# A change to a kernel

A Trainium2 kernel in raw Bass. Each change is traced through the code before it is run; then its result is given, and at the end why.

## The inputs

From the reference program:

~~~python
D_MODEL = 2048
BATCH = 1
SEQ = 256
DEPTH = 1
GRID_W = 64
CTX_LEN = 256
MIX_W = D_MODEL
GDN_W = MIX_W // 2
HYENA_W = MIX_W - GDN_W
GDN_HEADS = 8
GDN_HEAD_DIM = GDN_W // GDN_HEADS
GDN_CONV = 5
GDN_CHUNK = 64
HYENA_CONV = 3
HYENA_EMB = 33
HYENA_FILTER_W = 64
HYENA_DECAY_TARGET = 1e-2
HYENA_FAST_PCT = 0.3
HYENA_SLOW_PCT = 1.5
D_FF = ((8 * D_MODEL // 3 + 255) // 256) * 256
EPS = 1e-6
COL_K = 0
COL_V = COL_K + GDN_W
COL_Q = COL_V + GDN_W
COL_BETA = COL_Q + GDN_W
COL_Z = COL_BETA + 4 * GDN_HEADS
COL_HY = COL_Z + GDN_W
IN_COLS = COL_HY + 3 * HYENA_W
kernel_name = "hybrid_gdn_hyena_prefix_dit_block"
~~~

The reference program's inputs, by name, type and shape:

~~~text
x: float32 [1, 256, 2048]
c: float32 [1, 2048]
ctx: float32 [1, 256, 2048]
c_ctx: float32 [2048]
w_mod: float32 [1, 2048, 12288]
b_mod: float32 [1, 12288]
norm_pre_mix: float32 [1, 2048]
norm_post_mix: float32 [1, 2048]
norm_pre_ffn: float32 [1, 2048]
norm_post_ffn: float32 [1, 2048]
w_in: float32 [1, 2048, 7200]
conv_qkv: float32 [1, 5, 3072]
a_log: float32 [1, 2, 8]
dt_bias: float32 [1, 2, 8]
gdn_norm: float32 [1, 128]
conv_hy: float32 [1, 3, 3072]
conv_hy_b: float32 [1, 3072]
filt_w1: float32 [1, 33, 64]
filt_b1: float32 [1, 64]
filt_freq1: float32 [1, 64]
filt_w2: float32 [1, 64, 64]
filt_b2: float32 [1, 64]
filt_freq2: float32 [1, 64]
filt_w3: float32 [1, 64, 64]
filt_b3: float32 [1, 64]
filt_freq3: float32 [1, 64]
filt_w4: float32 [1, 64, 2048]
hyena_bias: float32 [1, 1024]
w_out: float32 [1, 2048, 2048]
w_gate: float32 [1, 2048, 5632]
w_up: float32 [1, 2048, 5632]
w_down: float32 [1, 5632, 2048]
~~~

## The kernel

This version passes the check below. Parts that the changes do not touch are left out, as marked.

~~~python
from contextlib import ExitStack
import numpy as np
import concourse.bass as bass
from concourse import mybir
F32 = mybir.dt.float32
F32R = mybir.dt.float32r
BF16 = mybir.dt.bfloat16
I32 = mybir.dt.int32
ALU = mybir.AluOpType
ACT = mybir.ActivationFunctionType
P = 128
D = 2048
KT_N = D // P
SEQ = 256
TOK = 512
CH = 128
NCHUNK = TOK // CH
HEADS = 8
# ... lines 19 to 22 left out
EPS = 1e-6
# ... lines 24 to 29 left out
TILE = 2048
ORDER = ((2, 3, 0, 1), (3, 2, 1, 0))
# ... lines 32 to 39 left out
class Stream:
# ... lines 41 to 54 left out
    def free(self, slots, p, i, j):
# ... lines 56 to 59 left out
        return None if g is None else self.tile(p, i, j) - g + 1
# ... lines 61 to 65 left out
    def at(self, t):
        p = next(p for p in reversed(list(self.phases.values())) if t >= p.base)
        return p, (t - p.base) // p.n, (t - p.base) % p.n
# ... lines 69 to 83 left out
        before = sum(1 for t in range(p.base) if self.raw[t] == s)
# ... lines 85 to 99 left out
    C, S = np.cos(t * w), np.sin(t * w)
# ... lines 101 to 114 left out
def build(nc, A, out):
    ctx = ExitStack()
    with ctx:
        base0 = (nc.sbuf_base + 63) // 64 * 64
        KB = 1024
        def at(name, kb, shape, dt=F32):
            return nc.alloc_sbuf_tensor_at(name, shape, dt, offset=base0 + int(kb * KB))
        def sem(name):
            return ctx.enter_context(nc.semaphore(name))
# ... lines 124 to 134 left out
        modc = at("mod", 128, [P, 2, 96])
        bmod = at("bmod", 128.75, [P, 96])
# ... lines 137 to 141 left out
        hv = [at(f"head_vectors{u}", kb, [P, 7 * NCHUNK * 2]) for u, kb in enumerate((131, 205.0625))]
# ... lines 143 to 167 left out
        att, bS, vt = ([at(f"{n}{d}", G0_ + 34 + 2 * q + d, [P, 2, P]) for d in range(2)] for q, n in enumerate(("attn", "S", "v_new")))
        vs = [at(f"v_scaled{d}", G0_ + 40 + 0.5 * d, [P, P]) for d in range(2)]
        oraw = at("o_raw", G0_ + 41, [P, 2, P])
        strict = at("strict_squares", 204.0625, [P, 2, P])
# ... lines 172 to 197 stand in the diff
        dft = at("dft", 80, [P, 4, 2, SEQ])
        pp = [[at(f"prod{part}{f}", kb, [P, HY_CH]) for f, kb in enumerate(kbs)]
              for part, kbs in enumerate(((162.0625, 166.0625), (170.0625, 179.0625)))]
# ... lines 201 to 215 left out
        uh = at("ff_up", 122, [P, 2, SEQ])
# ... lines 217 to 221 left out
        G = [ctx.enter_context(nc.psum_tensor(f"g{i}", [P, 512], F32)) for i in range(6)]
        O = [ctx.enter_context(nc.psum_tensor(f"o{i}", [P, 512], F32)) for i in range(2)]
        GA = Phase("gates", 1, 1, [2], [1])
        H0, Hf = Phase("head0", 3, 1, [0, 1, 0]), Phase("heads_first", 6, 1, [1, 0] * 3, [1, 0] * 3)
        H = Phase("heads", 12, 3, [1, 0] * 6, [1, 0] * 6, joined=True)
        HT = Phase("heads_tail", 11, 1, [1, 0] * 5 + [1], [1, 0] * 5 + [1])
        W0, W = Phase("out0", 2, 1), Phase("out", 2, 7)
# ... lines 229 to 242 left out
        kri_d = nc.dram_tensor("k_re_im_spilled", (P, KT_N, SEQ), F32, kind="Internal").ap()
        size = lambda p: DNK * P if p is DN else TILE
        landed = [sem(f"raw_landed{s}") for s in range(RAW_SLOTS)]
# ... lines 246 to 256 stand in the diff
        evac, taps_done, tanh_st, silu_done = sem("head_tile_out"), sem("conv_taps_done"), sem("conv_tanh"), sem("silu_done")
        z_tanh, zs_done, uh_t, uh_out = sem("z_tanh"), sem("z_silu_done"), sem("uh_transposed"), sem("uh_out")
        inv_pe, inv_act, inv_dve = sem("inverse_pe"), sem("inverse_act"), sem("inverse_dve")
        beta_rows, att_done = sem("beta_rows"), sem("attention_done")
        scan_pe, scan_act, scan_dve = ([sem(f"scan_{n}_{m}") for m in "fb"] for n in ("pe", "act", "dve"))
        o_pe, o_act, o_dve = sem("o_pe"), sem("o_act"), sem("o_dve")
        filt_in, filt_in2, fl_pe, fl_act, fl_dve = (sem("filter_mlp_in"), sem("filter_in"), sem("filter_pe"), sem("filter_act"),
                                                    sem("filter_dve"))
        kri_out, kri_in, dft_in = sem("k_re_im_stored"), sem("k_re_im_back"), sem("dft_back")
        hy_u, hy_p, hy_b, hy_y = sem("hyena_transformed"), sem("hyena_products"), sem("hyena_back"), sem("hyena_out")
        y_hi, y_lo, mix_hi, mix_lo = sem("hyena_hi"), sem("hyena_lo"), sem("mix_hi_ready"), sem("mix_lo_ready")
        wo_free, wo_sq, wo_sum, post1 = sem("out_bank_free"), sem("out_sq"), sem("out_sq_used"), sem("res_done")
        s2_sq, s2_sum, h2_f, h2_hi, h2_lo = sem("res_sq"), sem("res_sq_used"), sem("h2_f32"), sem("h2_hi"), sem("h2_lo")
        ff_half, ff_gate = sem("ff_half_out"), sem("ff_gate_summed")
# ... lines 271 to 293 left out
        def w_sp(e, d, h, name):
            wait_step(e, scan_pe[d], "sp", h, name)
# ... lines 296 to 301 left out
        def w_ov(e, h, name):
            wait_step(e, o_dve, "ov", h, name)
        HEAD_TILES, TAIL_TILES = "kvqzxh", "zxh" + "y" * HEADS
# ... lines 305 to 311 stand in the diff
            s = piece_slot(u, k)
            return 16 * (PAIR_USES[s] * pairs + sum(piece_slot(0, q) == s for q in range(16)) * u
# ... lines 314 to 324 left out
        IDN, TRI, ONES = sq[:, 0], (sq[:, 1], sq[:, 2]), sq[:, 3]
        hvv = [t[:].rearrange("p (t c d) -> p t c d", t=7, c=NCHUNK) for t in hv]
        BETA, HALF_BETA, EG, NEG_BETA_EG, E_REM, E_LAST, BETA_GAP = range(7)
        X, Y, Z, F, OO = G[0], G[1], G[2], (G[3], G[4]), G[5]
# ... lines 329 to 336 left out
        def newton(e, y, x, t):
            e.tensor_scalar(y.bitcast(I32), x.bitcast(I32), -0.5, float(0x5F3759DF), ALU.mult, ALU.add)
            e.drain()
            for _ in range(3):
                e.tensor_tensor(t, y, y, ALU.mult)
                e.drain()
                e.scalar_tensor_tensor(out=t, in0=t, scalar=-0.5, in1=x, op0=ALU.mult, op1=ALU.mult)
                e.drain()
                last = e.scalar_tensor_tensor(out=y, in0=t, scalar=1.5, in1=y, op0=ALU.add, op1=ALU.mult)
                e.drain()
            return last
# ... lines 348 to 373 left out
        def mod_column_sum(pe, n, sums, bank):
            pe.wait_ge(mtile_done, n)
            for b in range(4 * len(sums)):
                last = pe.matmul(bank[:, SEQ + b:SEQ + b + 1], sums[b // 4][:, b % 4 * P:(b % 4 + 1) * P], ONES[:, 0:1],
                                 start=True, stop=True)
            last.then_inc(macc_used, 1)
# ... lines 380 to 478 left out
        def head_piece(pe, p, i, j, kind, k0, k1):
            n, b = TOK if kind in "kv" else SEQ, O[p.split[j]]
            if k0 == 0:
                tile_ready(pe, p, i, j)
                wait_count(pe, evac, tile_number(p, i, j) - 1)
            for k in range(k0, k1):
                last = mm3(pe, b[:, :n], p.split[j], k, hh[:, k, :n], hl[:, k, :n], k == 0, k == KT_N - 1)
            if k1 == KT_N:
                last.then_inc(w_used, 1)
        def filter_mlp_pe(pe, l):
            if l:
                pe.wait_ge(fl_act, l)
# ... lines 491 to 493 left out
            pe.matmul(G[3][0:FW, 0:SEQ], w, x, start=True, stop=True).then_inc(fl_pe, 1)
        def filter_taps_pe(pe, s):
            t, n = s // 4, s % 4
            if s == 0:
                pe.wait_ge(fl_act, 3)
                pe.wait_ge(filt_in2, 16 * 4)
            if s >= 3:
# ... lines 501 to 516 stand in the diff
                w_iv(pe, HEADS - 1, "Z")
                pe.wait_ge(dft_in, 16)
            if q >= 2:
                pe.wait_ge(hy_p, q - 1)
            if q == 6:
                pe.wait_ge(uh_out, HEADS)
# ... lines 523 to 527 left out
        def hyena_back(pe, c):
# ... lines 529 to 531 left out
            for s in range(2):
                for q in range(4):
                    part, f = q // 2, q % 2
# ... lines 535 to 551 left out
        def gates_pe(pe, slot):
            if slot == 1:
                pe.wait_ge(gates_dve, 2)
                for c in range(NCHUNK):
                    last = pe.transpose(G[0][:, c * 64:c * 64 + 48], gb[0:48, 0, c * P:(c + 1) * P], IDN[0:48, 0:48])
                last.then_inc(gates_t, 1)
            elif slot == 3:
                pe.wait_ge(gates_dve, 3)
                for d in range(2):
                    pe.matmul(G[1][:, d * 32:(d + 1) * 32], TRI[d], gt[:, :, 8 * d:8 * d + 8], start=True, stop=True)
                pe.matmul(G[2][:, 0:64], ONES, gt[:, :, :], start=True, stop=True).then_inc(gates_t, 1)
        def head_pe(pe, p, i, j0, g, u):
            def pr(n):
                t, q = (n // 8, n % 8) if n < 16 else (2 + (n - 16) // 4, (n - 16) % 4)
                w = 2 if n < 16 else 4
                head_piece(pe, p, i, j0 + t, HEAD_TILES[t], w * q, w * q + w)
            def inv(step):
                inverse_pe(pe, g, u, step)
            def scan(step):
                if not (isinstance(g, int) and g == 0):
                    scan_pe_(pe, g - 1, 1 - u, step)
            def uh():
# ... lines 574 to 584 stand in the diff
            inv("U3"); pr(16); pr(17); pr(18); pr(19); inv("Y4"); pr(20); pr(21); pr(22); pr(23); inv("UT4"); inv("U4")
            pr(24); inv("Y5"); pr(25); pr(26); inv("UT5"); pr(27); inv("U5"); pr(28); inv("Y6"); pr(29); pr(30); pr(31)
            mod(); inv("UT6")
        def tail_pe(pe):
            g, u = HEADS - 1, 1
            def pr(n):
                if n < 44:
                    head_piece(pe, HT, 0, n // 4, TAIL_TILES[n // 4], 4 * (n % 4), 4 * (n % 4) + 4)
                else:
                    first_out_piece(pe, n // 4 - 11, n % 4)
            def inv(step):
                inverse_pe(pe, g, u, step)
            def scan(step):
                scan_pe_(pe, g - 1, 1 - u, step)
            def scan2(step):
                scan_pe_(pe, g, u, step)
            def uh():
                uh_pe(pe, g - 1, taps_count(g - 1, 5))
# ... lines 603 to 619 left out
        def _(pe):
            def chunk(m, *between):
                for j in range(4):
                    t = 4 * m + j
                    pe.wait_ge(mod_landed[t % 6], 16 * (t // 6 + 1))
                    if j == 0 and m >= 2:
                        pe.wait_ge(rows_out, m - 1)
                    for kk in range(4):
                        last = pe.matmul(O[m % 2][32 * kk:32 * kk + 32, :], cpad[:, 4 * j + kk],
                                         mraw[t % 6][:, kk * 512:(kk + 1) * 512], start=(j == 0), stop=(j == 3))
                    last.then_inc(mod_used, 1)
                    if j == 1 and m:
                        rows_to_columns(m - 1)
                    if j < len(between):
                        between[j]()
            def rows_to_columns(m):
                pe.wait_ge(rows_out, m + 1)
                if m:
                    pe.wait_ge(mod_cols, m)
                for b in range(4):
                    last = pe.matmul(G[1][:, b * 2:(b + 1) * 2], rows[:, b * P:(b + 1) * P], sel[:], start=True, stop=True)
                last.then_inc(rows_t, 1)
            def gates_part(i):
                for k in range(4 * i, 4 * i + 4):
# ... lines 644 to 679 stand in the diff
                head_pe(pe, H, i, 6, 2 * i + 2, 0)
            tail_pe(pe)
# ... lines 682 to 689 left out
            def sum_squares(m, u, first, last=False):
                pe.wait_ge(wo_sq, m + 1)
                pe.matmul(G[0][:, :SEQ], ONES, osq[:, u], start=first, stop=last).then_inc(wo_sum, 1)
# ... lines 693 to 779 left out
        def scan_act_(act, h, u, step):
# ... lines 781 to 787 left out
            for d in BOTH:
                w_sp(act, d, h, f"z{n}")
                if n < 3:
                    act.activation(vs[d][:], F[d][:, at_chunk(0)], ACT.Copy,
                                   scale=hvv[u][:, E_REM, ORDER[d][n], d:d + 1]).then_inc(scan_act[d], 1)
                if n >= 2:
                    act.copy(vt[d][:, 1], F[d][:, at_chunk(0)]).then_inc(scan_act[d], 1)
        def uh_act(act, h):
            act.wait_ge(uh_t, h + 1)
            act.copy(utok[:, :, bass.ds(h * P, P)], OO[:, 2 * P:4 * P].rearrange("p (t n) -> p t n", t=2)).then_inc(uh_out, 1)
        def filter_sin(act, l):
# ... lines 799 to 807 stand in the diff
            act.dma_start(sq[:], A["c_sq"]).then_inc(c_in, 16)
            act.wait_ge(c_in, 32)
            act.activation(cvec[:, 1], cvec[:, 0], ACT.Tanh, scale=0.5).then_inc(cs_act, 1)
            for k in range(0, KT_N, 4):
                act.dma_start(xc[:, k:k + 4], A["xc_t"][:, k:k + 4]).then_inc(x_in, 16)
            def rows_evac(m):
                act.wait_ge(mod_used, 4 * m + 4)
                if m:
                    act.wait_ge(rows_t, m)
                act.copy(rows[:], O[m % 2][:, :]).then_inc(rows_out, 1)
            def h_part(i):
                act.wait_ge(scal_ready, i + 1)
                for k in range(4 * i, 4 * i + 4):
                    act.activation(xc[:, k, 0:SEQ], xc[:, k, 0:SEQ], ACT.Identity, bias=modc[:, 0, k:k + 1],
                                   scale=scal[:, 0, 0, k:k + 1])
                act.drain()
# ... lines 824 to 851 stand in the diff
            rows_evac(7)
            split_hi(act, GA, 0, 0)
            h_part(3)
            split_hi(act, H0, 0, 0)
# ... lines 856 to 885 left out
            def evac_hy(p, i, j, taps_before, dst, middle, bias):
# ... lines 887 to 890 left out
                act.activation(dst, o, ACT.Identity, scale=middle, bias=bias).then_inc(evac, 1)
            def conv_tanh(h, t):
# ... lines 893 to 895 left out
                act.activation(th[:, 0:n], silu[t][:], ACT.Tanh, scale=0.5).then_inc(tanh_st, 1)
            def gates_act2():
                act.wait_ge(gates_dve, 4)
                act.activation(tabs[:, 4:6], tabs[:, 4:6], ACT.Exp)
# ... lines 900 to 910 stand in the diff
                def mc():
                    act.drain()
                    act.copy(mct[:].unsqueeze(1), taps[:, bass.ds(g + 1, 1), 2:15:5])
                    act.copy(hmct[:, 0:3].unsqueeze(1), hytaps[:, bass.ds(g, 1), 1:9:3])
                    act.copy(hmct[:, 3:6].unsqueeze(1), hybias[:, bass.ds(g, 1), :])
# ... lines 916 to 933 left out
                def inv(step):
                    inverse_act(act, g, u, step)
                def scan(step):
                    if not (isinstance(g, int) and g == 0):
                        scan_act_(act, g - 1, 1 - u, step)
# ... lines 939 to 942 left out
            def tail_act():
# ... lines 944 to 965 left out
                def inv(step):
                    inverse_act(act, g, u, step)
                def scan(step):
                    scan_act_(act, g - 1, 1 - u, step)
                def scan2(step):
                    scan_act_(act, g, u, step)
                def mh_(h0, h1):
                    w_ov(act, h1 - 1, "mix")
                    tile_done(act, HT, 0, HT.n - 1)
                    act.copy(mh[:, h0:h1], mixf[:, h0:h1]).then_inc(mix_hi, 1)
                def yh(c):
                    tile_done(act, HT, 0, HT.n - 1)
                    act.wait_ge(hy_y, c + 1)
                    act.copy(mh[:, 8 + 2 * c:10 + 2 * c], x0[:, 2 * c:2 * c + 2]).then_inc(y_hi, 1)
                inv("lf"); scan("vs0"); inv("be"); inv("vt"); scan("vs1"); uhc(); inv("sq"); inv("e2"); re(0); scan("vs2")
                inv("e1"); inv("qn"); inv("kT"); inv("qT"); inv("qe"); ev(0); re(1); scan("vn3"); scan("os"); ev(1)
                inv("Y1"); re(2); inv("Y2"); ev(2); inv("Y3"); re(3); inv("Y4"); tz(); ev(3); inv("Y5"); re(4); inv("Y6")
                uhc2(); scan2("vs0"); ev(4); re(5); scan2("vs1"); ev(5); re(6); ev(6); scan2("vs2"); re(7); ev(7); re(8)
                scan2("vn3"); ev(8); scan2("os"); ev(9); re(9); yh(0); yh(1); mh_(0, 7); ev(10); re(10); mh_(7, 8); yh(2)
# ... lines 985 to 990 stand in the diff
            tail_act()
            act.sem_inc(wo_free, 2)
            def out_act(p, i, m0):
                for j in range(2):
# ... lines 995 to 999 left out
                    act.activation(osq[:, j], O[j][:, :SEQ], ACT.Square).then_inc(wo_sq, 1)
# ... lines 1001 to 1049 left out
        mulv, addv, subv = ALU.mult, ALU.add, ALU.subtract
# ... lines 1051 to 1065 left out
        def head_pieces(v, pairs, u, k0, k1):
            for k in range(k0, k1):
                v.drain()
                v.wait_ge(mpiece_landed[piece_slot(u, k)], piece_landed(pairs, u, k))
                mod_piece(v, k, mpiece_h[piece_slot(u, k)][:], macc_h[:])
# ... lines 1071 to 1081 left out
        def modulation(v, n, chunks, count, bank):
            v.wait_ge(macc_used, count)
            w = 4 * chunks
            v.tensor_tensor(modc[:, 0, bass.ds(4 * n + 32, w)], bank[:, SEQ:SEQ + w], bmod[:, bass.ds(4 * n + 32, w)], addv)
# ... lines 1086 to 1201 left out
        def filter_taps_dve(v, s):
            t, n = s // 4, s % 4
            v.wait_ge(fl_pe, 4 + s)
            v.tensor_tensor(filt[:, t, n * 512:(n + 1) * 512], G[3 + s % 3][:, :], win[:, t, (n % 2) * 512:(n % 2 + 1) * 512],
                            mulv).then_inc(fl_dve, 1)
        def filter_sums_dve(v):
            v.drain()
            v.tensor_tensor(filt[0:1, 0, 0:HY_CH], filt[0:1, 0, 0:HY_CH], hb0[:], addv)
            v.memset(filt[0:1, 0, HY_CH:], 0.0)
            v.drain()
            for t in range(2):
                v.tensor_tensor(ab[:, 0, t], filt[:, t, 0:HY_CH], filt[:, t, HY_CH:], addv)
                last = v.tensor_tensor(ab[:, 1, t], filt[:, t, HY_CH:], filt[:, t, 0:HY_CH], subv)
            last.then_inc(fl_dve, 1)
        @block.vector
        def _(v):
# ... lines 1218 to 1229 left out
            def mod_columns(m):
                c0 = 4 * (m // 2) + 16 * (m % 2)
                v.wait_ge(rows_t, m + 1)
                v.tensor_tensor(modc[:, :, c0:c0 + 4], G[1][:, 0:8].rearrange("p (b q) -> p q b", q=2),
                                bmod[:, c0:c0 + 4].unsqueeze(1).broadcast_to([P, 2, 4]), addv).then_inc(mod_cols, 1)
            def h_scales(i):
# ... lines 1236 to 1241 left out
                for k in range(4 * i, 4 * i + 4):
                    v.tensor_scalar(xc[:, k, SEQ:TOK], xc[:, k, SEQ:TOK], scal[:, 1, 0, k:k + 1], modc[:, 1, k:k + 1],
                                    mulv, addv).then_inc(hx_ready, 1)
            def h_rest(i):
                for k in range(4 * i, 4 * i + 4):
                    v.wait_ge(h_hi, k + 1)
# ... lines 1248 to 1273 stand in the diff
            mod_columns(5)
            h_scales(2)
            mod_columns(6)
            h_rest(2)
            mod_columns(7)
# ... lines 1279 to 1283 left out
            v.memset(gb[0:48], 0.0).then_inc(gates_dve, 1)
# ... lines 1285 to 1312 left out
            def gates_dve2(slot):
                if slot == 1:
                    v.wait_ge(gates_t, 1)
                    g0 = G[0][:, 0:256].rearrange("p (c n) -> p c n", c=NCHUNK)
                    v.tensor_copy(gt[:], g0[:, :, 32:48]).then_inc(gates_dve, 1)
                    v.tensor_copy(tabs[:, BETA], g0[:, :, 0:16])
                elif slot == 3:
                    v.wait_ge(gates_t, 2)
                    v.tensor_copy(tabs[:, EG].rearrange("p c (d h) -> p d c h", d=2),
                                  G[1][:, 0:64].rearrange("p (d c h) -> p d c h", d=2, c=NCHUNK))
                    v.drain()
                    gl = G[2][:, 0:64].rearrange("p (c n) -> p c n", c=NCHUNK)
                    v.tensor_tensor(tabs[:, E_REM], gl, tabs[:, EG], subv)
                    v.tensor_copy(tabs[:, E_LAST], gl).then_inc(gates_dve, 1)
                elif slot == 5:
                    v.wait_ge(gates_act, 2)
                    v.scalar_tensor_tensor(out=tabs[:, NEG_BETA_EG], in0=tabs[:, NEG_BETA_EG], scalar=-1.0, in1=tabs[:, BETA],
                                           op0=mulv, op1=mulv)
                    v.tensor_scalar(tabs[:, HALF_BETA], tabs[:, BETA], 0.5, None, mulv)
# ... lines 1332 to 1349 stand in the diff
                def cc():
                    v.drain()
                    v.tensor_copy(ct[:].unsqueeze(1), taps[:, bass.ds(g + 1, 1), :])
                    v.tensor_copy(hct[:, 0:9].unsqueeze(1), hytaps[:, bass.ds(g, 1), :])
                    v.drain()
# ... lines 1355 to 1367 left out
                def inv(step):
                    inverse_dve(v, g, u, step)
                def scan(step):
# ... lines 1371 to 1383 stand in the diff
                inv("DT4"); inv("D4"); cv(1); inv("M5"); re(2); pc(11, 14); inv("DT5"); scan("mix"); inv("D5"); cv(2); re(3)
                inv("M6"); pc(14, 15); inv("DT6"); at_(); pc(15, 16); inv("D6"); sm(1); re(4); cv(4); zm(); sm(2); mod()
                inv("Z"); cv(5); re(5)
                v.drain()
            def tail_dve():
# ... lines 1389 to 1402 left out
                def inv(step):
                    inverse_dve(v, g, u, step)
                def scan(step):
                    scan_dve_(v, g - 1, 1 - u, step)
                def scan2(step):
                    scan_dve_(v, g, u, step)
                def hp(q):
                    c, f = q // 2, q % 2
                    b, part = chunks_of((X, Y)[f], 2), slice(c * SEQ, (c + 1) * SEQ)
# ... lines 1412 to 1439 left out
                cv(10); hy(3); ml_(7, 8); yl(2); yl(3); re(10)
                v.drain()
# ... lines 1442 to 1447 stand in the diff
            tail_dve()
            for m in range(8):
                p, i = (W, m - 1) if m else (W0, 0)
                for j in range(2):
                    refill(v, split_lo, p, i, j)
# ... lines 1453 to 1459 stand in the diff
            v.wait_ge(wo_sum, KT_N)
            v.tensor_scalar(r2[:, 1], G[0][:, :SEQ], 1.0 / D, EPS, mulv, addv)
            v.drain()
            newton(v, r2[:, 0], r2[:, 1], r2[:, 2])
# ... lines 1464 to 1468 left out
            for k in range(KT_N):
                v.scalar_tensor_tensor(out=xres[:, k], in0=ot[:, k], scalar=scal2[:, 0, k:k + 1], in1=xres[:, k],
                                       op0=mulv, op1=addv).then_inc(post1, 1)
# ... lines 1472 to 1484 left out
            def ff_dve(p, i, m0, lo, l0):
                for u in range(2):
# ... lines 1487 to 1496 left out
                    v.tensor_tensor(fa[:, u], uh[:, u], fs[:, u], mulv).then_inc(ff_act, 1)
# ... lines 1498 to 1506 left out
            def dn_dve(i):
                for j in range(DN.n):
                    refill(v, split_lo, DN, i, j)
# ... lines 1510 to 1516 stand in the diff
            v.drain()
            v.tensor_tensor(scal2[:, 2], modc[:, 0, 80:96], vec[:, 3], mulv)
            v.wait_ge(dn_sum, KT_N)
            v.tensor_scalar(r3[:, 1], G[0][:, :SEQ], 1.0 / D, EPS, mulv, addv)
# ... lines 1521 to 1525 left out
            for k in range(KT_N):
                v.scalar_tensor_tensor(out=res[:, k], in0=dn[:, k], scalar=scal2[:, 2, k:k + 1], in1=xres[:, k],
                                       op0=mulv, op1=addv).then_inc(fin, 1)
        @block.gpsimd
        def _(g):
            def piece(n, k):
                return A["w_mod_t"][4 * n + k // 4][:, k % 4 * 512:(k % 4 + 1) * 512]
            def head_load(h, u):
# ... lines 1534 to 1540 stand in the diff
            g.dma_start(fw[:, FW:2 * FW], A["filt_w2"]).then_inc(filt_in, 16)
            g.dma_start(fw[:, 2 * FW:3 * FW], A["filt_w3"]).then_inc(filt_in, 16)
            g.dma_start(fw[:, 3 * FW:3 * FW + 2 * HY_CH], A["filt_w4"]).then_inc(filt_in2, 16)
            g.dma_start(hb0[:], A["hyena_bias"]).then_inc(filt_in2, 16)
            g.dma_start(win[:], A["c_win"]).then_inc(filt_in2, 16)
            g.dma_start(dft_f[:], A["c_dft"][:, 0:2]).then_inc(filt_in2, 16)
            g.dma_start(vec[:], A["norms_t"]).then_inc(consts_in, 16)
            g.dma_start(bmod[:], A["b_mod_t"]).then_inc(consts_in, 16)
            g.dma_start(levf[:], A["c_lev"]).then_inc(consts_in, 16)
            g.dma_start(taps[:], A["conv_qkv_t"]).then_inc(consts_in, 16)
            g.dma_start(hytaps[:], A["conv_hy_t"]).then_inc(consts_in, 16)
            g.dma_start(hybias[:], A["conv_hy_b_t"]).then_inc(consts_in, 16)
            g.dma_start(small[32:48, 0:1], A["a_log_t"]).then_inc(consts_in, 16)
            g.dma_start(small[32:48, 1:2], A["dt_bias_t"]).then_inc(consts_in, 16)
# ... lines 1555 to 1565 stand in the diff
                    g.wait_ge(mtile_done, HEAD_PIECES + 4 * (t - 1))
                g.dma_start(mtile_o[t % 2][:], A["w_mod_t"][32 + t]).then_inc(mtile_landed[t % 2], 16)
            tile_done(g, Fb, Fb.iters - 1, Fb.n - 1)
            with g.Fori(0, DN.iters) as i:
                for k in range(16):
                    wait_count(g, mtile_done, HEAD_PIECES + 64 + 16 * i + k - 3)
                    g.dma_start(mpiece_d[k % 4][:], piece(20 + i, k)).then_inc(dpiece_landed[k % 4], 16)
        @block.sync
        def _(sp):
            def load(p, i, j):
                n = st.free(st.raw, p, i, j)
                if n is not None:
                    sp.wait_ge(lo_ready, n)
                a, first, step = src[p.name]
                sp.dma_start(raw[p.raw[j]][:, :size(p)], a[step * i + first[j]]).then_inc(landed[p.raw[j]], 16)
            def stream(p):
                if p.iters <= 2:
# ... lines 1583 to 1591 stand in the diff
                            load(p, i, j)
                else:
                    with sp.Fori(0, p.iters) as i:
                        for j in range(p.n):
                            load(p, i, j)
            def mod_load(t):
                if t >= 6:
                    sp.wait_ge(mod_used, t - 5)
                sp.dma_start(mraw[t % 6][:], A["w_mod_t"][4 * (t // 8) + 16 * (t // 4 % 2) + t % 4]).then_inc(mod_landed[t % 6], 16)
            sp.wait_ge(c_in, 32)
            for t in range(32):
# ... lines 1603 to 1612 stand in the diff
            sp.dma_start(xres[:], A["xres_t"]).then_inc(res_in, 16)
            stream(W)
            for p in (Fa0, Fa, Fb, DN):
                stream(p)
            for m in range(KT_N):
                sp.wait_ge(fin, m + 1)
                sp.dma_start(out[m], res[:, m]).then_inc(stored, 16)
            sp.wait_ge(stored, 16 * KT_N)
# ... lines 1621 to 1680 left out
~~~

## The check

Each version is built for the chip and then run in the instruction-level simulator with its race detector on. The run must end, and the outputs must be finite and agree with the reference within bounds. A version can fail by a data race, a semaphore race, a deadlock, NaN or inf, wrong values, a read of memory that it has not written, or a refusal by the build. The simulator fills memory that was never written with NaN and refuses most reads of bytes that still belong to an earlier tile.

## Change 1, to the kernel above

~~~diff
--- before.py
+++ after.py
@@ -172,26 +172,27 @@
         rqe = at("q_scales", 205.3125, [P, 4])
         ssb = at("sumsq_o", 205.375, [P, 4, 2])
         xc = at("xc", 156, [P, KT_N, TOK])
-        xsq = at("x_sq", 188, [P, 2, TOK])
+        xsq = at("x_sq", 188, [P, 4, TOK])
         rr = at("rms", 192, [P, 3, TOK])
         rows = at("mod_rows", 198, [P, TOK])
         cpad = at("c_padded", 201.0625, [P, KT_N, 32])
         sel = at("row_select", 203.0625, [P, 2])
-        mraw = [at(f"w_mod_raw{s}", kb, [P, TILE]) for s, kb in enumerate((88, 104, 96, 112, 132, 148))]
+        mraw = [at(f"w_mod_raw{s}", kb, [P, TILE]) for s, kb in enumerate((88, 104, 96, 112, 64, 72))]
+        mraw_h = at("w_mod_raw_h", 80, [P, TILE])
         macc_h = at("w_mod_sum_h", 80, [P, 512])
         mpiece_h = [at(f"w_mod_piece_h{s}", 82 + 2 * s, [P, 512]) for s in range(3)]
         macc_o = at("w_mod_sum_o", 148, [P, 4, 512])
         mtile_o = [at(f"w_mod_tile_o{s}", 188 + 8 * s, [P, TILE]) for s in range(2)]
         macc_d = at("w_mod_sum_d", 22, [P, 512])
         mpiece_d = [at(f"w_mod_piece_d{s}", 24 + 2 * s, [P, 512]) for s in range(4)]
-        gb = at("gate_rows", 148, [P, 3, TOK])
+        gb = at("gate_rows", 188, [P, 3, TOK])
         filt = at("filt", 8, [P, 2, 2 * HY_CH])
         dft_f = at("dft_front", 24, [P, 2, 2, SEQ])
         fm = at("filter_mlp", 28, [FW, 4, SEQ])
         hb0 = at("hy_bias", 36, [1, HY_CH])
         fw = at("filter_w", 40, [FW, 3 * FW + 2 * HY_CH])
         ab = at("taps_sum_diff", 48, [P, 2, 2, HY_CH])
-        kri_f = at("k_re_im_front", 64, [P, 4, 4, SEQ])
+        kri_f = [at(f"k_re_im_front{part}", kb, [P, 2, 4, SEQ]) for part, kb in enumerate((132, 148))]
         win = at("window", 80, [P, 2, HY_CH])
         fv = at("filter_v", 207.0625, [FW, 8])
         kri = at("k_re_im", 32, [P, KT_N, TOK])[:, :, SEQ:]
@@ -246,11 +247,12 @@
         hi_ready, lo_ready, w_used = sem("w_hi_ready"), sem("w_lo_ready"), sem("w_tile_used")
         c_in, consts_in, x_in, res_in, stored = sem("c_in"), sem("consts_in"), sem("x_in"), sem("res_in"), sem("stored")
         cs_ready, cs_act, xsq_done, xsum_done, xn_done = sem("c_ready"), sem("c_act"), sem("x_squared"), sem("x_summed"), sem("x_normed")
-        xsq_used = sem("x_sq_used")
+        xsq_used, xsum_rows = sem("x_sq_used"), sem("x_sum_rows")
         mod_landed = [sem(f"mod_landed{s}") for s in range(6)]
         mod_used, rows_out, rows_t, mod_cols = sem("mod_tile_used"), sem("mod_rows_out"), sem("mod_rows_t"), sem("mod_cols")
         mpiece_landed, mtile_landed, dpiece_landed = ([sem(f"mod_{n}_landed{s}") for s in range(c)]
                                                       for n, c in (("head", 3), ("out", 2), ("down", 4)))
+        first_landed, first_used = sem("mod_first_landed"), sem("mod_first_used")
         mtile_done, macc_used = sem("mod_late_piece_done"), sem("mod_sum_used")
         scal_ready, hx_ready, h_hi, h_lo = sem("scales_ready"), sem("h_ctx_scaled"), sem("h_hi_ready"), sem("h_lo_ready")
         gates_act, gates_dve, gates_t = sem("gates_act"), sem("gates_dve"), sem("gates_pe")
@@ -305,7 +307,7 @@
         FIRST_OUT = (0, 1, 2, 3, 4, 5, 6, 8, 9, 10, 11, 12, 13, 14, 15, 7)
         def tile_number(p, i, j):
             return st.tile(p, i, j) - 1
-        PAIR_USES, HEAD_PIECES = (11, 11, 10), 16 * HEADS
+        PAIR_USES, HEAD_PIECES = (11, 11, 10), 16 * (HEADS - 1)
         def piece_slot(u, k):
             return (k + u) % 3
         def piece_landed(pairs, u, k):
@@ -501,16 +503,17 @@
                 pe.wait_ge(fl_dve, s + 1)
             pe.matmul(G[3 + s % 3][:, :], fm[:, 0, t * P:(t + 1) * P], fw[:, 3 * FW + n * 512:3 * FW + (n + 1) * 512],
                       start=True, stop=True).then_inc(fl_pe, 1)
-        def filter_dft_pe(pe, q):
+        def filter_dft_pe(pe, q, t):
             part, f, n = q // 4, (q // 2) % 2, q % 2
-            if q == 0:
-                pe.wait_ge(fl_dve, 12)
-            if q >= 3:
-                pe.wait_ge(fl_act, q + 1)
-            for t in range(2):
-                last = pe.matmul(G[3 + q % 3][:, :], dft_f[:, part, t, f * P:(f + 1) * P], ab[:, part, t, n * 512:(n + 1) * 512],
-                                 start=(t == 0), stop=(t == 1))
-            last.then_inc(fl_pe, 1)
+            if t == 0:
+                if q == 0:
+                    pe.wait_ge(fl_dve, 12)
+                if q >= 3:
+                    pe.wait_ge(fl_act, q + 1)
+            last = pe.matmul(G[3 + q % 3][:, :], dft_f[:, part, t, f * P:(f + 1) * P], ab[:, part, t, n * 512:(n + 1) * 512],
+                             start=(t == 0), stop=(t == 1))
+            if t:
+                last.then_inc(fl_pe, 1)
         def hyena_forward(pe, q):
             c, f = q // 2, q % 2
             if q == 0:
@@ -574,11 +577,8 @@
                 if not (isinstance(g, int) and g == 0):
                     uh_pe(pe, g - 1, taps_count(g - 1, 5))
             def mod():
-                mod_column_sum(pe, 16 * g + 32, [macc_h], F[1])
-            def mod0():
-                if isinstance(g, int) and g == 0:
-                    mod_column_sum(pe, 16, [macc_h], F[1])
-            uh(); pr(0); pr(1); scan("z0"); inv("tok"); mod0(); scan("s0"); pr(2); scan("k1"); pr(3); scan("z1"); inv("dec")
+                mod_column_sum(pe, 16 * g + 16, [macc_h], F[1])
+            uh(); pr(0); pr(1); scan("z0"); inv("tok"); scan("s0"); pr(2); scan("k1"); pr(3); scan("z1"); inv("dec")
             scan("s1"); pr(4); scan("k2"); pr(5); inv("kT"); scan("z2"); inv("qT"); pr(6); scan("s2"); pr(7); scan("k3")
             inv("kk"); scan("o2"); scan("z3"); pr(8); scan("o3"); inv("u"); pr(9); inv("Y1"); pr(10); inv("UT1"); pr(11)
             inv("U1"); pr(12); inv("Y2"); pr(13); scan("tr"); inv("UT2"); inv("U2"); pr(14); inv("Y3"); pr(15); inv("UT3")
@@ -644,36 +644,56 @@
                     pe.wait_ge(h_lo, k + 1)
                     last = mm3(pe, G[2][:, :TOK], GA.split[0], k, hh[:, k, :], hl[:, k, :], k == 0, k == KT_N - 1)
                 return last
-            pe.wait_ge(cs_ready, 1)
-            def squares(k0, k1):
-                for k in range(k0, k1):
-                    pe.wait_ge(xsq_done, k + 1)
-                    pe.matmul(G[0][:, :TOK], ONES, xsq[:, k % 2], start=(k == 0), stop=(k == KT_N - 1)).then_inc(xsq_used, 1)
+            def squares(j):
+                pe.wait_ge(xsq_done, j + 1)
+                for kk in range(4):
+                    last = pe.matmul(G[0][32 * kk:32 * kk + 32, :], ONES[:, 0:32], xsq[:, kk], start=(j == 0), stop=(j == 3))
+                last.then_inc(xsq_used, 1)
+            def squares_sum():
+                pe.wait_ge(xsum_rows, 1)
+                pe.matmul(G[2][:, :], ONES, rr[:, 2], start=True, stop=True).then_inc(xsum_done, 1)
             def mlp(l):
                 filter_mlp_pe(pe, l)
             def taps_(s0, s1):
                 for s in range(s0, s1):
                     filter_taps_pe(pe, s)
-            def spectrum(q):
-                filter_dft_pe(pe, q)
+            def spectrum(n):
+                filter_dft_pe(pe, n // 2, n % 2)
+            def first_chunk(j):
+                pe.wait_ge(first_landed, 16 * (j + 1))
+                for kk in range(4):
+                    last = pe.matmul(G[5][32 * kk:32 * kk + 32, :], cpad[:, 4 * j + kk], mraw_h[:, kk * 512:(kk + 1) * 512],
+                                     start=(j == 0), stop=(j == 3))
+                last.then_inc(first_used, 1)
+            pe.wait_ge(cs_ready, 1)
             mlp(0)
-            chunk(0, lambda: mlp(1), lambda: mlp(2), lambda: squares(0, 4), lambda: squares(4, 8))
-            chunk(1, lambda: squares(8, 12), lambda: squares(12, 16), lambda: taps_(0, 2), lambda: taps_(2, 4))
-            chunk(2, lambda: taps_(4, 6), lambda: taps_(6, 8))
-            chunk(3, *(lambda q=q: spectrum(q) for q in range(4)))
-            chunk(4, *(lambda q=q: spectrum(q) for q in range(4, 8)))
-            for m in range(5, 8):
+            mlp(1)
+            chunk(0, lambda: mlp(2), lambda: taps_(0, 3), lambda: taps_(3, 8), lambda: squares(0))
+            chunk(1, lambda: squares(1), lambda: squares(2), lambda: squares(3), squares_sum)
+            for m in range(2, 6):
+                chunk(m, *(lambda n=n: spectrum(n) for n in range(4 * m - 8, 4 * m - 4)))
+            for m in range(6, 8):
                 chunk(m)
             rows_to_columns(7)
             tile_ready(pe, GA, 0, 0)
             for i in range(4):
                 last = gates_part(i)
             last.then_inc(w_used, 1)
-            for k in range(0, KT_N, 4):
-                head_piece(pe, H0, 0, 0, "k", k, k + 4)
-                gates_pe(pe, k // 4)
-            head_piece(pe, H0, 0, 1, "v", 0, KT_N)
+            head_piece(pe, H0, 0, 0, "k", 0, 8)
+            first_chunk(0)
+            head_piece(pe, H0, 0, 0, "k", 8, KT_N)
+            first_chunk(1)
+            gates_pe(pe, 1)
+            head_piece(pe, H0, 0, 1, "v", 0, 8)
+            gates_pe(pe, 3)
+            first_chunk(2)
+            head_piece(pe, H0, 0, 1, "v", 8, KT_N)
+            first_chunk(3)
             head_piece(pe, H0, 0, 2, "q", 0, KT_N)
+            pe.wait_ge(rows_out, 9)
+            for b in range(4):
+                last = pe.matmul(G[4][:, b * 2:(b + 1) * 2], rows[:, b * P:(b + 1) * P], sel[:], start=True, stop=True)
+            last.then_inc(rows_t, 1)
             head_pe(pe, Hf, 0, 0, 0, 0)
             with pe.Fori(0, H.iters) as i:
                 head_pe(pe, H, i, 0, 2 * i + 1, 1)
@@ -799,9 +819,9 @@
             act.wait_ge(fl_dve, l + 1)
             act.activation(fm[:, 0], fm[:, 1], ACT.Sin).then_inc(fl_act, 1)
         def filter_evac(act, q):
-            n = q % 2
+            part, f, n = q // 4, (q // 2) % 2, q % 2
             act.wait_ge(fl_pe, 12 + q)
-            act.copy(kri_f[:, q // 2, 2 * n:2 * n + 2], G[3 + q % 3][:, :].rearrange("p (c n) -> p c n", c=2)).then_inc(fl_act, 1)
+            act.copy(kri_f[part][:, f, 2 * n:2 * n + 2], G[3 + q % 3][:, :].rearrange("p (c n) -> p c n", c=2)).then_inc(fl_act, 1)
         @block.scalar
         def _(act):
             act.dma_start(cvec[:, 0], A["c_t"]).then_inc(c_in, 16)
@@ -824,28 +844,33 @@
                 for k in range(4 * i, 4 * i + 4):
                     act.wait_ge(hx_ready, k + 1)
                     act.copy(hh[:, k], xc[:, k]).then_inc(h_hi, 1)
-            def squares(k0, k1):
-                for k in range(k0, k1):
-                    if k >= 2:
-                        act.wait_ge(xsq_used, k - 1)
-                    act.activation(xsq[:, k % 2], xc[:, k], ACT.Square).then_inc(xsq_done, 1)
+            def squares(j):
+                if j:
+                    act.wait_ge(xsq_used, j)
+                act.activation(xsq[:], xc[:, 4 * j:4 * j + 4], ACT.Square).then_inc(xsq_done, 1)
             for l in range(3):
                 filter_sin(act, l)
             act.wait_ge(x_in, 16 * KT_N // 4)
-            squares(0, 6)
+            squares(0)
             rows_evac(0)
-            squares(6, KT_N)
+            for j in range(1, 4):
+                squares(j)
+            act.wait_ge(xsq_used, 4)
+            act.activation(rr[:, 2], G[0][:, :], ACT.Copy, scale=1.0 / 32).then_inc(xsum_rows, 1)
             rows_evac(1)
+            filter_evac(act, 0)
+            filter_evac(act, 1)
             rows_evac(2)
-            for q in range(3):
-                filter_evac(act, q)
+            filter_evac(act, 2)
+            filter_evac(act, 3)
             rows_evac(3)
             h_part(0)
-            for q in range(3, 7):
-                filter_evac(act, q)
+            filter_evac(act, 4)
+            filter_evac(act, 5)
             rows_evac(4)
+            h_part(1)
+            filter_evac(act, 6)
             filter_evac(act, 7)
-            h_part(1)
             rows_evac(5)
             rows_evac(6)
             h_part(2)
@@ -900,11 +925,16 @@
                 act.activation(tabs[:, 3], tabs[:, 2], ACT.Exp)
                 act.activation(tabs[:, 2], tabs[:, 2], ACT.Exp).then_inc(gates_act, 1)
             def first_act():
-                gates_act2()
                 for t in range(3):
                     refill(act, split_hi, H0, 0, t)
                     evac_qkv(H0, 0, t, 0, t, taps[:, 0, 5 * t + 2:5 * t + 3])
+                    if t == 1:
+                        act.wait_ge(rows_t, 8)
+                        act.wait_ge(first_used, 4)
+                        act.copy(rows[:], G[5][:, :]).then_inc(rows_out, 1)
                     conv_tanh(0, t)
+                    if t == 0:
+                        gates_act2()
             def head_act(p, i, j0, g, u):
                 def re(t):
                     refill(act, split_hi, p, i, j0 + t)
@@ -985,6 +1015,7 @@
                 yh(3)
             first_act()
             head_act(Hf, 0, 0, 0, 0)
+            act.wait_ge(kri_out, 32)
             with act.Fori(0, H.iters) as i:
                 head_act(H, i, 0, 2 * i + 1, 1)
                 head_act(H, i, 6, 2 * i + 2, 0)
@@ -1248,26 +1279,24 @@
                     v.tensor_tensor(hl[:, k], xc[:, k], hh[:, k].bitcast(F32), subv).then_inc(h_lo, 1)
             for l in range(3):
                 filter_mlp_dve(v, l)
+            for s in range(8):
+                filter_taps_dve(v, s)
+            filter_sums_dve(v)
             v.wait_ge(consts_in, 16 * N_CONST)
             v.tensor_copy(lev[:], levf[:])
             v.tensor_scalar(small[:, 3:4], small[:, 2:3], 0.5, None, mulv)
             mod_columns(0)
-            for s in range(6):
-                filter_taps_dve(v, s)
+            v.wait_ge(xsum_done, 1)
+            v.tensor_scalar(rr[:, 1], G[2][:, :], 1.0 / D, EPS, mulv, addv)
+            v.drain()
+            newton(v, rr[:, 0], rr[:, 1], rr[:, 2])
             mod_columns(1)
-            for s in range(6, 8):
-                filter_taps_dve(v, s)
-            filter_sums_dve(v)
-            v.wait_ge(xsq_used, KT_N)
-            v.tensor_scalar(rr[:, 1], G[0][:, :], 1.0 / D, EPS, mulv, addv)
-            v.drain()
-            newton(v, rr[:, 0], rr[:, 1], rr[:, 2])
-            mod_columns(2)
             for k in range(KT_N):
                 v.tensor_tensor(xc[:, k], xc[:, k], rr[:, 0], mulv)
+            mod_columns(2)
             h_scales(0)
+            h_rest(0)
             mod_columns(3)
-            h_rest(0)
             h_scales(1)
             mod_columns(4)
             h_rest(1)
@@ -1332,18 +1361,15 @@
                     v.tensor_tensor(tabs[:, BETA_GAP, :, 0:HEADS], tabs[:, BETA, :, 0:HEADS], tabs[:, BETA, :, HEADS:], subv)
                     v.memset(tabs[:, BETA_GAP, :, HEADS:], 0.0)
             def first_dve():
-                def pc(k0, k1):
-                    head_pieces(v, 0, 0, k0, k1)
-                gates_dve2(1)
-                pc(0, 2)
-                gates_dve2(3)
-                pc(2, 4)
-                gates_dve2(5)
                 for t in range(3):
                     refill(v, split_lo, H0, 0, t)
                     conv_qkv(H0, 0, t, t, taps[:, 0])
-                    pc(4 + 4 * t, 8 + 4 * t)
+                    if t == 0:
+                        gates_dve2(1)
                     conv_silu(0, t)
+                    gates_dve2((3, 5, None)[t])
+                v.wait_ge(rows_t, 9)
+                v.tensor_tensor(modc[:, 0, 48:52], G[4][:, 0:8:2], bmod[:, 48:52], addv)
             def head_dve(p, i, j0, g, u):
                 def re(t):
                     refill(v, split_lo, p, i, j0 + t)
@@ -1371,13 +1397,10 @@
                     if not (isinstance(g, int) and g == 0):
                         scan_dve_(v, g - 1, 1 - u, step)
                 def pc(k0, k1):
-                    head_pieces(v, 0 if p is Hf else i + 1, 1 - u, k0, k1)
+                    head_pieces(v, 0 if p is Hf else i + 1 - u, u, k0, k1)
                 def mod():
-                    modulation(v, g + 5, 1, g + 2, F[1])
-                def mod0():
-                    if isinstance(g, int) and g == 0:
-                        modulation(v, 4, 1, 1, F[1])
-                inv("hv"); scan("v0"); cc(); mod0(); pc(0, 1); scan("v1"); pc(1, 3); scan("S0"); scan("w1"); inv("nr"); scan("S1")
+                    modulation(v, g + 5, 1, g + 1, F[1])
+                inv("hv"); scan("v0"); cc(); pc(0, 1); scan("v1"); pc(1, 3); scan("S0"); scan("w1"); inv("nr"); scan("S1")
                 inv("kt"); scan("v2"); scan("w2"); pc(3, 5); scan("v3"); pc(5, 6); scan("S2"); pc(6, 7); scan("w3"); inv("bb")
                 inv("A"); inv("U0"); inv("ag"); inv("M1"); pc(7, 9); inv("DT1"); inv("D1"); scan("nb"); inv("M2"); inv("DT2")
                 pc(9, 10); inv("D2"); cv(0); inv("M3"); inv("DT3"); inv("D3"); re(0); inv("M4"); sm(0); pc(10, 11); re(1)
@@ -1442,6 +1465,7 @@
             v.drain()
             first_dve()
             head_dve(Hf, 0, 0, 0, 0)
+            v.wait_ge(kri_out, 32)
             with v.Fori(0, H.iters) as i:
                 head_dve(H, i, 0, 2 * i + 1, 1)
                 head_dve(H, i, 6, 2 * i + 2, 0)
@@ -1453,7 +1477,7 @@
                     if 2 * m + j < 15:
                         out_pieces(v, 64 * (2 * m + j) // 15, 64 * (2 * m + j + 1) // 15)
             v.drain()
-            modulation(v, 0, 4, HEADS + 1, G[2])
+            modulation(v, 0, 4, HEADS, G[2])
             v.drain()
             v.tensor_tensor(scal2[:, 0], modc[:, 0, 32:48], vec[:, 1], mulv)
             v.scalar_tensor_tensor(out=scal2[:, 1], in0=modc[:, 0, 64:80], scalar=1.0, in1=vec[:, 2], op0=addv, op1=mulv)
@@ -1510,7 +1534,7 @@
                     if j < 10:
                         down_pieces(v, i, *((2 * j, 2 * j + 2) if j < 6 else (j + 6, j + 7)))
                 v.drain()
-                modulation(v, 12 + i, 1, HEADS + 2 + i, G[4])
+                modulation(v, 12 + i, 1, HEADS + 1 + i, G[4])
             with v.Fori(0, DN.iters - 1) as i:
                 dn_dve(i)
             dn_dve(DN.iters - 1)
@@ -1534,7 +1558,7 @@
                 for k in range(16):
                     wait_count(g, mtile_done, 16 * h + k + 1 - piece_gap(u, k))
                     s = piece_slot(u, k)
-                    g.dma_start(mpiece_h[s][:], piece(12 + h, k)).then_inc(mpiece_landed[s], 16)
+                    g.dma_start(mpiece_h[s][:], piece(13 + h, k)).then_inc(mpiece_landed[s], 16)
             g.dma_start(fw[0:EMB, 0:FW], A["filt_w1"]).then_inc(filt_in, 16)
             g.dma_start(fm[0:EMB, 3], A["c_pos"]).then_inc(filt_in, 16)
             g.dma_start(fv[:], A["filt_v"]).then_inc(filt_in, 16)
@@ -1555,11 +1579,15 @@
             g.dma_start(small[:, 2:3], A["gdn_norm_t"]).then_inc(consts_in, 16)
             g.dma_start(small[:, 3:4], A["gdn_norm_t"]).then_inc(consts_in, 16)
             g.wait_ge(lo_ready, 1)
+            for j in range(4):
+                if j:
+                    g.wait_ge(first_used, j)
+                g.dma_start(mraw_h[:], A["w_mod_t"][48 + j]).then_inc(first_landed, 16)
+            g.wait_ge(first_used, 4)
             head_load(0, 0)
-            head_load(1, 1)
             with g.Fori(0, H.iters) as i:
+                head_load(2 * i + 1, 1)
                 head_load(2 * i + 2, 0)
-                head_load(2 * i + 3, 1)
             w_ov(g, HEADS - 1, "mix")
             for t in range(16):
                 if t >= 2:
@@ -1583,9 +1611,10 @@
                     for i in range(p.iters):
                         for j in range(p.n):
                             if p is HT and j == 4:
-                                sp.wait_ge(macc_used, HEADS)
+                                sp.wait_ge(macc_used, HEADS - 1)
                                 sp.dma_start(dft[:], A["c_dft"]).then_inc(dft_in, 16)
                                 tile_done(sp, H, 2, 7)
+                                sp.wait_ge(kri_out, 32)
                                 sp.dma_start(kri, kri_d).then_inc(kri_in, 16)
                             if p is Fa0 and j == 2:
                                 sp.wait_ge(hy_b, 4)
@@ -1603,10 +1632,12 @@
                 mod_load(t)
             sp.wait_ge(fl_dve, 11)
             stream(GA)
+            sp.wait_ge(mod_used, 30)
+            stream(H0)
             sp.wait_ge(fl_act, 11)
-            sp.dma_start(kri_d, kri_f[:].rearrange("p a c n -> p (a c) n")).then_inc(kri_out, 16)
-            sp.wait_ge(kri_out, 16)
-            for p in (H0, Hf, H, HT, W0):
+            for part in range(2):
+                sp.dma_start(kri_d[:, 8 * part:8 * part + 8], kri_f[part][:].rearrange("p f c n -> p (f c) n")).then_inc(kri_out, 16)
+            for p in (Hf, H, HT, W0):
                 stream(p)
             tile_done(sp, HT, 0, HT.n - 1)
             sp.wait_ge(hy_p, 8)
~~~

### Trace

1. Hunks in order.
- Layout: `xsq` grows to 4 rows (188..196 KB). `mraw` slots 4 and 5 move from 132/148 to 64/72. New `mraw_h` at 80..88. `gb` moves to 188..194. `kri_f` is split into 132..140 and 148..156.
- Semaphores: `xsum_rows`, `first_landed`, `first_used`.
- `HEAD_PIECES` becomes 112.
- PE: `filter_dft_pe` takes one `t` per call. `mod0` goes. Squares use four 32-column tiles in G[0], then a sum in G[2]. A first chunk goes to G[5] and its columns to G[4].
- ACT: batched squares, reordered evacuations, a ninth `rows` copy, a `kri_out` wait.
- DVE: taps come earlier, `first_dve` has no pieces, and piece and modulation counts shift.
- Pool: four `mraw_h` loads, then seven `head_load`s. SP: H0 streams before the spill, which becomes two DMAs.

2. `xsq` 188..196 overlaps `rr` 192..198. Can a square be lost? ACT writes `rr[:, 2]` (196..198), which is outside `xsq`. DVE writes `rr[:, 1]` (194..196) only after `v.wait_ge(xsum_done, 1)`. That follows PE's `xsum_rows` wait, which follows ACT's `act.wait_ge(xsq_used, 4)`. All PE reads of `xsq` are complete by then, and so is PE's read of `rr[:, 2]` before `newton` reuses it.

3. Value of the sum. Quadrant kk of G[0] holds, in each of 32 rows, the column sum of k=4j+kk over j=0..3. `start=(j == 0)` clears only its own bank × quadrant by the Trainium skill's PSUM page, so the four groups coexist. The copy scales by 1/32, and ONES over 128 rows gives the full sum of squares. `ACT.Copy` from PSUM to SBUF is legal.

4. Filter counts. `fl_dve`: 3 mlp + 8 taps + 1 sum = 12, as q=0 waits. `fl_act`: 3 + 8 = 11, as SP waits. Tap s=3 needs `fl_dve` 4, which is tap 0 out of G[3]. DVE now does all taps before `mod_columns(0)`, and PE issues all taps inside chunk 0 with no need of `mod_cols`, so no cycle forms there.

5. Chunks by hand.
- Chunk 0, j=3: `mod_used` reaches 4, then squares(0). ACT has already squared group 0 and evacuates row 0.
- Chunk 1: squares(1..3), then the sum, which waits only on ACT work preceding `rows_evac(1)`.
- Chunk 2: q0, q1.
- Chunk 3: q2; q3 at j=2 wants `fl_act` 4, evac 0, issued before `rows_evac(2)`.
- Chunk 4: q4 wants 5 (evac 1); q5 wants 6 (evac 2). `rows_to_columns(3)` wants `rows_out` 4 and `mod_cols` 3; DVE's `mod_columns(2)` precedes `h_rest(0)`.
- Chunk 5: q6 wants 7. `rows_to_columns(4)` wants `mod_cols` 4, after `h_rest(0)`, which needs ACT `h_part(0)`, placed just after `rows_evac(3)`. q7 wants 8 (evac 4), issued after `h_part(0)`.
- ACT's evac 6 after `h_part(1)` wants `fl_pe` 18 from chunk 5 j=1, which needs nothing later from ACT.
- Chunks 6 and 7 keep their pattern. The sequence advances throughout.

6. Do the interleaved halves of a spectrum group spoil an accumulation? Between t=0 and t=1 PE writes O banks and G[1] only; q runs in G[3..5]. The group's `has_written` bits stay.

7. Moved `mraw` at 64..80. `ab` is [P,2,2,1024] fp32 = 16 KB, 48..64, and ends where slot 4 begins. The old `kri_f` is gone from there. H0 raw tiles then wait for `mod_used` 30: tiles t=28 and t=29, the last users of slots 4 and 5, are the 29th and 30th. The raw addresses themselves are left out.

8. `kri_f` at 132 and 148: both were `mraw` slots before, so nothing else occupied them during the modulation. Evac 0 writes there before GA. `xc` begins at 156, exactly its end. Who may overwrite before the spill? ACT and DVE wait `kri_out` 32 before the H loops, but not before Hf. In Hf g=0, so scan and uh steps are skipped. The addresses of the remaining Hf targets are left out. Index check: old row (2part+f)*4+c equals 8part + 4f + c in the new store. Two DMAs give 32, and every wait asks the full 32, as the DMA page of the Trainium skill requires. SP's reload waits it too.

9. `mraw_h` at 80..88 shares bytes with `win`, `macc_h` and `mpiece_h`. Pool starts after `lo_ready` 1; DVE finished the taps before that split. Each reload waits `first_used` j, and PE waits 16(j+1), so only one load is in flight on that semaphore. `head_load(0, 0)` follows `first_used` 4, and DVE writes `macc_h` only after a piece has landed.

10. First chunk values: tiles 48+j belong to chunk 12, columns 48..51. `cpad` and quadrants are used as in `chunk`, and `G[4][:, 0:8:2]` takes the q=0 columns into `modc[:, 0, 48:52]`. ACT's copy waits `rows_t` 8 and `first_used` 4. `rows_out` goes 8 to 9, as PE waits; `rows_t` goes to 9, as DVE waits. G[5]'s last filter reader, evac 5, precedes `h_part(2)` on ACT, whose `h_hi` PE waits for.

11. Can PE overwrite G[4] before DVE reads it? In Hf scans are skipped, and `mod()` waits `mtile_done` 16, produced by DVE after that read. Only inverse steps remain, whose banks are left out. The removed `mod0` wrote F[1] right after `inv("tok")` with no wait but `mtile_done`, which suggests the bank is idle there.

12. Gates order. PE: k tile, two first chunks, `gates_pe(1)`, half of v, `gates_pe(3)`. DVE: refill, conv 0, `gates_dve2(1)`, silu 0 (tanh 0 is before `gates_act2` on ACT), then slot 3. PE's v half needs tile 1, apparently split before these waits. ACT's `gates_act2` wants `gates_dve` 4, from DVE slot 3. At t=1 ACT waits `first_used` 4 after evacuating v, while PE's fourth chunk needs only Pool. No cycle.

13. Piece accounting. Heads g=0..6 use u=0,1,0,...; pairs `i + 1 - u` gives i for head 2i+1 and i+1 for head 2i+2. Uses per pair: slot 0 6+5, slot 1 5+6, slot 2 5+5, matching (11, 11, 10). `piece(13 + h)` matches `modulation(g + 5)`: 4·5+32=52=4·13. `macc_used`: 7 by heads, then 8 at `HEADS`, then `HEADS + 1 + i`; PE waits 16g+16; the `dft` load waits 7. All agree.

14. `gb` at 188..194 overlaps `xsq` and `rr[:, 0:1]`, dead by the memset after `mod_columns(7)`. Its transpose now runs after DVE's first conv, and `rows`, `cpad` and `sel` stay live through H0. The conv buffer addresses are left out, so no overlap is shown. `hh`/`hl` placement is also left out; `h_rest(2)` comes after `rows_t` 7, past all spectra.

15. Weighing: all printed counts, banks and values close. The riskiest new access is `mraw_h` over `win` and the piece buffers, closed by `g.wait_ge(lo_ready, 1)` and `g.wait_ge(first_used, 4)`. Next is `kri_f` kept through Hf, guarded by the `kri_out` waits before H. Forecast: the version is expected to pass, with residual risk of a race in unprinted addresses.

Verdict before the run: it passes the check (chance of passing: 80 in 100).

### Result

The version passed the check. It also gave the right result on a Trainium2 chip.

## Why change 1 passed

A near version failed with a data race:

~~~text
RaceCondition: Single-core race (core 0)
READ(k_re_im_front1_155) without proper synchronization with prior op WRITE(gate_rows_147) which is DVE instruction #124, but this READ is only synchronized with DVE instructions through #123. The current op is SDMA packets on HWDGE queue of SP (qSPDynamicHW) engines 0,1,2,3,4,5,6,7,8,9,10,11,12,13,14,15 (#37 on engine 0).
Prior Instruction I-6758 : DVE Memset out=[dt.float32@gate_rows_147_set:[[1536, 48], [1, 1536]]] mode=Const constant=0  update:S[gates_dve]++1
[cut]
~~~

From that version to this one:

~~~diff
--- before.py
+++ after.py
@@ -186,5 +186,5 @@
         macc_d = at("w_mod_sum_d", 22, [P, 512])
         mpiece_d = [at(f"w_mod_piece_d{s}", 24 + 2 * s, [P, 512]) for s in range(4)]
-        gb = at("gate_rows", 148, [P, 3, TOK])
+        gb = at("gate_rows", 188, [P, 3, TOK])
         filt = at("filt", 8, [P, 2, 2 * HY_CH])
         dft_f = at("dft_front", 24, [P, 2, 2, SEQ])
~~~

The tight place is the longer life of the filter spectrum. `kri_f` part 1 now lies at 148 to 156 KB, and `stream(H0)` stands before the spill. The bytes must survive until SP's DMA into `kri_d`, which waits `sp.wait_ge(fl_act, 11)`. That wait covers ACT's writes and says nothing of later DVE writes.

In the near version `gb` was still `at("gate_rows", 148, ...)`. The memset covers 1536 fp32, or 6144 bytes: 148 to 154 KB. The message names exactly this pair: SP's READ of `k_re_im_front1` against DVE's memset #124, while the read is synchronized only through #123. Rule, from the message: a read of shared bytes must be ordered with the prior write. Zeros in the stored spectrum would be the likely effect; no run shows the values.

The line `gb = at("gate_rows", 188, ...)` removes the overlap. Its new bytes, 188 to 194 KB, held `xsq` and `rr[:, 0]`. PE finished reading `xsq` before `xsum_done`, for which DVE waits. The multiplies that read `rr[:, 0]` come earlier on DVE, and a `v.drain()` stands right before the memset. The `kri_out` 32 waits on ACT and DVE before the H loop guard the spectrum later.

The trace in hindsight. The forecast was right. Steps 8 and 14 come nearest. Step 14 cleared the new place of `gb`, but neither step paired the old place with `kri_f` part 1, so the real risk was only half closed; step 15 ranked `mraw_h` first instead.

Step 14 is false in "Its transpose now runs after DVE's first conv". PE's transpose waits `gates_dve` 2, with no wait on that conv. What follows the conv is DVE's copy in `gates_dve2(1)`.

Step 10 is false in "whose `h_hi` PE waits for". `gates_part` waits `h_lo`, which DVE raises after its own wait on `h_hi`, so the order that step 10 needs still holds, by way of DVE.

The other counts hold on recount: `fl_pe` 3 + 8 + 7 = 18, slot uses 11, 11, 10, and 7 head loads.

Steps 7, 8, 11, 12 and 14 rested partly on left-out addresses, banks or bodies, step 11 with a guess from `mod0`. The simulator pass reports no race at those places.

To carry over. When a change moves a buffer and delays the DMA that reads it, list each buffer whose bytes overlap the new place and check not only the producer's writes but also that every write to them is ordered either before the producer's writes or after that DMA has completed.
